# A change to a kernel

A Trainium2 kernel in raw Bass. Each change is traced through the code before it is run; then its result is given, and at the end why.

## The inputs

From the reference program:

~~~python
D_MODEL = 1024
BATCH = 1
SEQ = 1024
DEPTH = 1
DEC_BATCH = 1
DEC_SEQ = 64
PAST_LEN = 512
CHUNK = 64
D_CONV = 1024
CONV_W = 3
N_HEADS = 16
N_KV_HEADS = 4
HEAD_DIM = 64
GQA_GROUP = N_HEADS // N_KV_HEADS
WINDOW = 128
WINDOW_CHUNKS = WINDOW // CHUNK
ROPE_THETA = 10000.0
ATTN_SCALE = HEAD_DIM ** -0.5
N_EXPERTS = 64
TOP_K = 8
N_EXPERT_GROUPS = 8
TOPK_GROUPS = 4
D_EXPERT = 256
D_SHARED = 256
ROUTED_SCALE = 2.5
DISPATCH_BLOCK = 128
EPS = 1e-6
Q_DIM = N_HEADS * HEAD_DIM
KV_DIM = N_KV_HEADS * HEAD_DIM
SPLITS = (D_CONV, D_CONV, D_CONV, Q_DIM, KV_DIM, KV_DIM, D_MODEL, D_MODEL)
D_IN = sum(SPLITS)
kernel_name = 'hybrid_stream_conv_swa_moe_step'
_drawn_inputs = setup_inputs
def setup_inputs(seed: int = 0) -> dict:
    key = jax.random.key(seed)
    ks = jax.random.split(key, 24)
    def nrm(k, shape, s):
        return jax.random.normal(k, shape, jnp.float32) * s
    L = DEPTH
    return {
        'x_prompt': nrm(ks[0], (BATCH, SEQ, D_MODEL), 1.0),
        'x_sample': nrm(ks[1], (DEC_BATCH, DEC_SEQ, D_MODEL), 1.0),
        'cache_k': nrm(ks[2], (L, DEC_BATCH, WINDOW, N_KV_HEADS, HEAD_DIM), 1.0),
        'cache_v': nrm(ks[3], (L, DEC_BATCH, WINDOW, N_KV_HEADS, HEAD_DIM), 1.0),
        'state_conv': nrm(ks[4], (L, DEC_BATCH, CONV_W - 1, D_CONV), 1.0),
        'c_prompt': nrm(ks[5], (BATCH, D_MODEL), 1.0),
        'c_sample': nrm(ks[6], (DEC_BATCH, D_MODEL), 1.0),
        'w_ada': nrm(ks[7], (L, D_MODEL, 6 * D_MODEL), 0.5 * D_MODEL ** -0.5),
        'b_ada': nrm(ks[8], (L, 6 * D_MODEL), 0.02),
        'w_in': nrm(ks[9], (L, D_MODEL, D_IN), D_MODEL ** -0.5),
        'w_conv': nrm(ks[10], (L, CONV_W, D_CONV), CONV_W ** -0.5),
        'w_conv_out': nrm(ks[11], (L, D_CONV, D_MODEL), D_CONV ** -0.5),
        'w_attn_o': nrm(ks[12], (L, Q_DIM, D_MODEL), Q_DIM ** -0.5),
        'attn_sinks': nrm(ks[13], (L, N_HEADS), 0.5),
        'w_mix_out': nrm(ks[14], (L, D_MODEL, D_MODEL), D_MODEL ** -0.5),
        'w_router': nrm(ks[15], (L, D_MODEL, N_EXPERTS), D_MODEL ** -0.5),
        'router_bias': nrm(ks[16], (L, N_EXPERTS), 0.01),
        'w_exp_gate': nrm(ks[17], (L, N_EXPERTS, D_MODEL, D_EXPERT), D_MODEL ** -0.5),
        'w_exp_up': nrm(ks[18], (L, N_EXPERTS, D_MODEL, D_EXPERT), D_MODEL ** -0.5),
        'w_exp_down': nrm(ks[19], (L, N_EXPERTS, D_EXPERT, D_MODEL), D_EXPERT ** -0.5),
        'w_sh_gate': nrm(ks[20], (L, D_MODEL, D_SHARED), D_MODEL ** -0.5),
        'w_sh_up': nrm(ks[21], (L, D_MODEL, D_SHARED), D_MODEL ** -0.5),
        'w_sh_down': nrm(ks[22], (L, D_SHARED, D_MODEL), D_SHARED ** -0.5),
        'final_gain': 1.0 + nrm(ks[23], (D_MODEL,), 0.02),
    }
def setup_inputs(seed=0):
    import zlib
    import numpy as np
    out = dict(_drawn_inputs(seed))
    spreads = {}
    factors = {'attn_sinks': 8.0, 'final_gain': 2.904}
    for name, (base, spread) in spreads.items():
        noise = np.random.default_rng([zlib.crc32(name.encode()), seed]).standard_normal(out[name].shape)
        drawn = base * np.exp(spread * noise) if base else spread * noise
        out[name] = __import__('jax').numpy.asarray(drawn.astype(out[name].dtype))
    for name, factor in factors.items():
        out[name] = (out[name] * factor).astype(out[name].dtype)
    return out
~~~

## The kernel

This version passes the check below. Parts that the changes do not touch are left out, as marked.

~~~python
import numpy as np
import concourse.bass as bass
from concourse import mybir
from contextlib import ExitStack
F32 = mybir.dt.float32
F32R = mybir.dt.float32r
BF16 = mybir.dt.bfloat16
I32 = mybir.dt.int32
ALU = mybir.AluOpType
ACT = mybir.ActivationFunctionType
AX = mybir.AxisListType
P = 128
D = 1024
KT = D // P
# ... lines 15 to 19 left out
CHUNK = 64
WINDOW = 128
NQ, NKV, HD = 16, 4, 64
# ... lines 23 to 36 left out
NCOL = NBP
# ... lines 38 to 83 left out
class Program:
    def __init__(self, nc, I, O):
        self.nc, self.I, self.O = nc, I, O
# ... lines 87 to 89 left out
    def link_of(self, eng, name):
        if name not in self.links:
            self.links[name] = Link(eng, self.kept_sem(f"chain_{name}"))
# ... lines 93 to 98 left out
    def kept_sem(self, name):
        return self.top.enter_context(self.nc.semaphore(name))
# ... lines 101 to 107 left out
    def sb(self, name, shape, dt=F32):
        cm = self.nc.sbuf_tensor(name, shape, dt)
        t = cm.__enter__()
        self.live[name] = cm
        return t
# ... lines 113 to 120 left out
    def load_ahead(self, sp, src, cols, sem):
        sp.dma_start(self.w_ahead[:, :, :], src[:, cols].rearrange("(k p) n -> p k n", p=P)).then_inc(sem, 16)
    def free(self, *names):
        for n in names:
            self.live.pop(n).__exit__(None, None, None)
    def build(self):
        nc = self.nc
        self.live = {}
        with self.top:
# ... lines 130 to 132 left out
            self.mod_rows = nc.dram_tensor("mod_rows", (96, P), F32, kind="Internal").ap()
# ... lines 134 to 136 left out
            self.loaded_con = self.kept_sem("loaded_con")
            self.stored = self.kept_sem("stored")
            self.n_stored = 0
            self.place_w = self.sb("place_w", [P, NCOL])
            self.place_x = self.sb("place_x", [P, NCOL], I32)
            self.blk_ord = self.sb("blk_ord", [1, NBP], I32)
            self.blk_split = self.sb("blk_split", [1, NBP], I32)
# ... lines 144 to 149 stand in the diff
            self.sh_a = shared[:, 0:DSH // P * TOK].rearrange("p (f n) -> p f n", n=TOK)
            self.sh_wd = shared[:, DSH // P * TOK:SHARED].rearrange("p (f n) -> p f n", n=D)
            self.oT_lo = self.cT_hi = self.alias("early_late_r", [P, KT, TOK], F32R)
            early_late = self.sb("early_late", [P, NT * D])
            self.mix_room = early_late[:, SHARED:NT * D]
            self.wqkv = early_late[:, 0:2 * KT * 512].rearrange("p (b k n) -> p b k n", b=2, k=KT)
            self.oT = early_late[:, 0:KT * TOK].rearrange("p (k n) -> p k n", k=KT)
            self.mix_room = early_late[:, SHARED:NT * D]
            self.cv_room = early_late[:, :]
            self.h_lo, self.hT = self.both("hT", [P, KT, TOK])
            self.oT_hi, self.cT = self.both("third", [P, KT, TOK])
            self.qT = self.cT[:, :, :].rearrange("p k n -> p (k n)").rearrange("p (n h q) -> p n h q", n=17, q=CHUNK)
            self.cT_lo, self.h2T = self.oT_hi, self.cT
            self.h_hi, self.mix_w = self.both("fourth", [P, KT, TOK])
            self.w_ahead = self.sb("w_ahead", [P, KT, P])
# ... lines 165 to 168 left out
            self.end_stage()
            self.attention()
# ... lines 171 to 176 stand in the diff
            self.conv_branch()
            self.end_stage()
            self.branch("cv", C_GC, "w_conv_out", self.cT, self.cT_hi, self.cT_lo)
# ... lines 180 to 186 stand in the diff
            self.free("shared_again")
            self.combine()
            self.end_stage()
    def x_rows(self, t):
        return self.I["x_prompt"][0, t * P:(t + 1) * P, :] if t < NT - 1 else self.I["x_sample"][0]
    def front(self):
        nc, I = self.nc, self.I
        S = self.sem
        c_loaded, b_loaded, m_zeroed = S("c_loaded"), S("b_ada_loaded"), S("mrow_zeroed")
        w_ring = [S(f"w_ada_slot{i}") for i in range(4)]
        c_sig, c_silu, ada_step, row_done, mod_t, mod_col, mod_stored = map(
            S, ("c_sig", "c_silu", "ada_step", "ada_row", "mod_t", "mod_col", "mod_stored"))
# ... lines 199 to 204 stand in the diff
        w_ada = I["w_ada"][0].rearrange("(p k) n -> k p n", k=KT)
        hT, mod = self.hT, self.modcol
# ... lines 207 to 209 left out
        with ExitStack() as st:
# ... lines 211 to 222 left out
            tcos, tsin = (self.w_ahead[:, 4 * i:4 * i + 4, :].rearrange("p k n -> p (k n)") for i in range(2))
# ... lines 224 to 233 left out
            NSTEP = 3 * KT
            LATER = range(3, 11)
            with nc.Block() as block:
                @block.sync
                def _(sp):
                    self.clear_old(sp)
                    def step(s):
                        rnd, k = divmod(s, KT)
                        if s >= 4:
                            sp.wait_ge(ada_step, s - 3)
                        sp.dma_start(ring[:, s % 4, :], w_ada[k][:, rnd * 2048:(rnd + 1) * 2048]).then_inc(w_ring[s % 4], 16)
# ... lines 245 to 247 left out
                    for g, c in enumerate(("c_prompt", "c_sample")):
                        sp.dma_start(c_ld[:, g, :], I[c][0].rearrange("(p k) -> p k", k=KT)).then_inc(c_loaded, 16)
# ... lines 250 to 262 stand in the diff
                    O = self.O
                    keep = WINDOW - DEC
                    for o, c in (("sample_k", "cache_k"), ("sample_v", "cache_v")):
                        sp.dma_start(O[o][0, 0, 0:keep].rearrange("w h d -> w (h d)"),
                                     I[c][0, 0, DEC:WINDOW].rearrange("w h d -> w (h d)")).then_inc(self.stored, 16)
                    sp.wait_ge(row_done, 3)
                    rows = self.mod_rows.rearrange("(g r c j) p -> c g r (j p)", g=2, r=3, c=4)
                    for c in range(4):
                        sp.dma_start(rows[c], mrow[32 * c:32 * c + 2, :, :]).then_inc(mod_stored, 16)
                    sp.wait_ge(kst, 2)
                    sp.wait_ge(vst, 2)
                    for g, (ok, ov) in enumerate((("prompt_k", "prompt_v"), ("sample_k", "sample_v"))):
                        a, b = (0, P) if g == 0 else (keep, WINDOW)
                        sp.dma_start(O[ok][0, 0, a:b].rearrange("w h d -> w (h d)"), kkeep[0:b - a, g, :]).then_inc(self.stored, 16)
                        sp.dma_start(O[ov][0, 0, a:b].rearrange("w h d -> w (h d)"), vkeep[0:b - a, g, :]).then_inc(self.stored, 16)
                    self.n_stored += 6
                    sp.wait_ge(self.stored, 16 * self.n_stored)
                    sp.wait_ge(kc, 48)
                    sp.wait_ge(mod_stored, 64)
                @block.gpsimd
# ... lines 283 to 288 stand in the diff
                @block.tensor
                def _(pe):
                    def step(s):
                        rnd, k = divmod(s, KT)
                        pe.wait_ge(w_ring[s % 4], 16 * (s // 4 + 1))
                        if rnd and k == 0:
                            pe.wait_ge(row_done, rnd)
                        for c in range(4):
                            last = pe.matmul(pm[32 * c:32 * c + 32, :], cT[:, k, :], ring[:, s % 4, c * 512:(c + 1) * 512],
                                             start=(k == 0), stop=(k == KT - 1))
                        last.then_inc(ada_step, 1)
# ... lines 300 to 319 left out
                    for s in range(KT):
                        step(s)
# ... lines 322 to 357 left out
                def _(dve):
                    link = self.link_of(dve, "dve")
                    def norm(t):
                        R = rows_of(t)
                        dve.wait_ge(sq, t + 1)
                        dve.tensor_scalar(m[:R, t:t + 1], ss[:R, t:t + 1], 1.0 / D, EPS, ALU.mult, ALU.add).then_inc(ms, 1)
# ... lines 364 to 367 left out
                        dve.tensor_scalar(xn[:R, t % 2, :], x[:R, t % 3, :], ri[:R, t:t + 1], None,
                                          ALU.mult).then_inc(xn_ready, 1)
# ... lines 370 to 378 left out
                    def row(rnd):
                        dve.wait_ge(ada_step, (rnd + 1) * KT)
                        dve.scalar_tensor_tensor(mrow[:, rnd, :], pm[:, :], one[:, rnd:rnd + 1], mrow[:, rnd, :],
                                                 ALU.add, ALU.add).then_inc(row_done, 1)
                    def rope(u):
# ... lines 384 to 390 left out
                        src, tc, ts = halves(pp[u % 2]), halves(tcos), halves(tsin)
# ... lines 392 to 398 left out
                        for half, sign in enumerate((ALU.subtract, ALU.add)):
# ... lines 400 to 402 left out
                            else:
                                dst = rot[:R, u % 2, :].rearrange("p (h w s d) -> p h w s d", w=2, s=2, d=HALF)[:, :, :, half, :]
                                a, b = (v[:, :, half, :].unsqueeze(2).to_broadcast([R, nh, 2, HALF]) for v in (tc, ts))
# ... lines 406 to 418 left out
                    dve.tensor_tensor(cT[:, :, 0:2].rearrange("p k g -> p g k"), c_ld[:, :, :], c_sg[:, :, :],
                                      ALU.mult).then_inc(c_silu, 1)
# ... lines 421 to 433 left out
                    for u in range(NU):
# ... lines 435 to 437 left out
                        if u + 4 < NT:
                            norm(u + 4)
# ... lines 440 to 445 stand in the diff
                    bias = I["b_ada"][0].rearrange("(r c n) -> c r n", r=3, c=4)
                    for c in range(4):
                        act.dma_start(mrow[32 * c:32 * c + 2, :, :], bias[c].partition_broadcast(2)).then_inc(b_loaded, 16)
                    act.dma_start(self.con[:, :], I["con"]).then_inc(self.loaded_con, 16)
# ... lines 450 to 459 left out
                    def evac(t):
# ... lines 461 to 463 left out
                        for k in range(4):
                            last = act.activation(hT[:, k, t * P:t * P + R], npt[:, 0, k * P:k * P + R],
# ... lines 466 to 468 left out
                    def values(u):
# ... lines 470 to 475 left out
                        if t < NT - 1:
                            act.copy(V2[:, 2 * t, :], v)
                            if t:
                                act.copy(V2[CHUNK:P, 2 * t - 1, :], v[0:CHUNK])
                            last = act.copy(V2[0:CHUNK, 2 * t + 1, :], v[CHUNK:P])
                        else:
                            last = act.copy(V2[0:CHUNK, 18, :], v)
                        last.then_inc(v_ev, 1)
                    def heads(u):
# ... lines 485 to 487 left out
                        if cb < 2:
                            for c in range(R // CHUNK):
                                last = act.copy(qT[:, 2 * t + c, cb * 4:cb * 4 + 4, :], pt[u % 2][:, :, c * CHUNK:(c + 1) * CHUNK])
# ... lines 491 to 509 left out
                    heads(NU - 1)
                    act.wait_ge(q_t, NU + 1)
                    act.copy(kT[:, :, SEQ:SEQ + WINDOW], pt[NU % 2][:, :, :]).then_inc(q_ev, 1)
# ... lines 513 to 520 stand in the diff
        hT, hs = self.hT, (self.h_hi, self.h_lo)
        kT, qT, V2, oT = self.kT, self.qT, self.V2, self.oT
        units = [(n, hf) for n in range(17) for hf in range(2)]
        def keys(n):
            if n == 16:
                return SEQ, WINDOW, DEC, 16, 18
            if n == 0:
                return 0, CHUNK, 0, 0, None
            if n == 1:
                return 0, P, 0, 0, None
            return (n - 2) * CHUNK, P, CHUNK, n - 2, n
# ... lines 532 to 540 stand in the diff
            es = sb("at_es", [P, 2, 4])
            rs = sb("at_rs", [P, 2, 4])
            z = sb("at_z", [P, 2, 4])
# ... lines 544 to 546 left out
            pt2 = sb("at_pt2", [CHUNK, 2, 512])
            sc = [ps(f"at_s{i}", [P, 2, 512]) for i in range(2)]
            p1 = ps("at_p1", [P, 512])
            p2 = ps("at_p2", [CHUNK, 512])
            po = [ps(f"at_po{i}", [P, 512]) for i in range(2)]
            with nc.Block() as block:
# ... lines 553 to 561 stand in the diff
                        pool.tensor_copy(hs[0][:, k, :], hT[:, k, :]).then_inc(h_hi_done, 1)
                @block.tensor
                def _(pe):
                    def scores(u):
                        n, hf = units[u]
                        ks, a, b, _, _ = keys(n)
                        if u >= 2:
                            pe.wait_ge(sexp, u - 1)
                        for i in (0, 2, 1, 3):
                            half, g = slice(i // 2 * HD, i // 2 * HD + HD), hf * 2 + i % 2
                            last = pe.matmul(sc[u % 2][:, i // 2, (i % 2) * 192:(i % 2) * 192 + a + b],
                                             qT[half, n, 2 * g:2 * g + 2, :], kT[half, g, ks:ks + a + b],
                                             start=True, stop=True)
                        last.then_inc(sc_done, 1)
                    def transposes(u):
                        n, hf = units[u]
                        _, a, b, _, _ = keys(n)
                        pe.wait_ge(pn, u + 1)
                        if u:
                            pe.wait_ge(ev, u)
# ... lines 582 to 586 left out
                        last.then_inc(t1d, 1)
                    def values(u):
                        n, hf = units[u]
                        _, a, b, va, vb = keys(n)
                        pe.wait_ge(ev, u + 1)
                        if u >= 2:
                            pe.wait_ge(oev, u - 1)
                        for g in range(2):
                            kv = (hf * 2 + g) * HD
                            for at, keys_n, w in ((va, a, pt1), (vb, b, pt2)):
                                for half in range(2 if keys_n else 0):
                                    i = half * 2 + g
                                    last = pe.matmul(po[u % 2][half * HD:half * HD + HD, g * P:g * P + P], V2[0:keys_n, at, kv:kv + HD],
                                                     w[0:keys_n, u % 2, i * P:(i + 1) * P], start=(w is pt1), stop=(w is pt2 or b == 0))
                        last.then_inc(od, 1)
# ... lines 602 to 607 left out
                            values(u - 1)
                        transposes(u)
                    values(len(units) - 1)
# ... lines 611 to 623 stand in the diff
                        b2 = u % 2
                        dve.wait_ge(sc_done, u + 1)
                        v = sc[b2][:, :, 0:384].rearrange("p b (a k) -> p b a k", a=2)[:, :, :, 0:a + b]
                        link(dve.tensor_reduce(m[:, b2, :].rearrange("p (b a) -> p b a", b=2), v, AX.X, ALU.max))
                        link(dve.scalar_tensor_tensor(nm[:, b2, :], m[:, b2, :], -SCALE, nsink[:, hf * 4:hf * 4 + 4], ALU.mult, ALU.min))
                        dve.tensor_tensor(ds_[:, b2, :], sink[:, hf * 4:hf * 4 + 4], nm[:, b2, :], ALU.add).then_inc(mx, 1)
                    def tail(u):
# ... lines 631 to 633 left out
                        dve.wait_ge(sexp, u + 1)
                        link(dve.tensor_tensor(z[:, b2, :], rs[:, b2, :], es[:, b2, :], ALU.add))
                        link(dve.reciprocal(rz[:, b2, :], z[:, b2, :]))
                        dve.tensor_tensor(pr[:, b2, :, 0:a + b], pr[:, b2, :, 0:a + b],
                                          rz[:, b2, :].unsqueeze(2).to_broadcast([P, 4, a + b]), ALU.mult).then_inc(pn, 1)
                    def split_h(k):
                        dve.wait_ge(h_hi_done, k + 1)
                        dve.tensor_tensor(hs[1][:, k, :], hT[:, k, :], hs[0][:, k, :].bitcast(F32), ALU.subtract).then_inc(h_lo_done, 1)
# ... lines 642 to 650 left out
                def _(act):
                    link = self.link_of(act, "act")
                    def exps(u):
# ... lines 654 to 656 left out
                        act.wait_ge(mx, u + 1)
                        if u >= 2:
                            act.wait_ge(t1d, u - 1)
# ... lines 660 to 663 left out
                        last.then_inc(sexp, 1)
                    def evac(u):
                        n, hf = units[u]
                        _, a, b, _, _ = keys(n)
                        act.wait_ge(t1d, u + 1)
                        if u >= 2:
                            act.wait_ge(od, u - 1)
# ... lines 671 to 673 left out
                        last.then_inc(ev, 1)
                    def out(u):
                        n, hf = units[u]
                        act.wait_ge(od, u + 1)
                        act.copy(oT[:, hf * 4:hf * 4 + 4, n * CHUNK:(n + 1) * CHUNK],
                                 po[u % 2][:, 0:4 * CHUNK].rearrange("p (j q) -> p j q", q=CHUNK)).then_inc(oev, 1)
# ... lines 680 to 688 left out
    def conv_branch(self):
        nc, I, O = self.nc, self.I, self.O
        S = self.sem
# ... lines 692 to 699 stand in the diff
        h = (self.h_hi, self.h_lo)
        PASSES = ((0, 0), (0, 1), (1, 0))
        with ExitStack() as st:
            sb = lambda n, s, d=F32: st.enter_context(nc.sbuf_tensor(n, s, d))
            ps = lambda n, s, d=F32: st.enter_context(nc.psum_tensor(n, s, d))
# ... lines 705 to 712 stand in the diff
            acc = sb("cv_acc", [P, LEN - 2])
            tail = sb("cv_tail", [P, 32])
            ph = [ps(f"cv_ph{i}", [P, 4, 512]) for i in range(2)]
            COLS = (C_C, C_X, C_B)
            def pieces(half):
                p = ph[half]
# ... lines 719 to 721 left out
                return ap.rearrange("p (c n) -> p c n", n=CH) if n == 3 * CH else ap
            with nc.Block() as block:
# ... lines 724 to 731 stand in the diff
                        sp.dma_start(w[jj % 3][:, :, :], w_in[:, cols].rearrange("(k p) n -> p k n", p=P)).then_inc(w_loaded[jj % 3], 16)
                    for jj in range(1, 3):
                        load(0, jj)
                    def step(i, jjs):
                        for jj in jjs:
                            sp.wait_ge(w_lo, i * 6 + (jj + 1))
                            load(i, jj + 3)
                    with sp.Fori(0, KT // 2 - 1) as i:
                        step(i, range(6))
                    step(KT // 2 - 1, range(3))
                    sp.wait_ge(w_lo, 3 * KT - 2)
                    self.load_ahead(sp, w_in, slice(C_GC, C_GC + P), self.branch_w["cv"])
                    sp.wait_ge(tail_ev, 1)
# ... lines 745 to 751 stand in the diff
                    pe.transpose(ph[0][:, 0, 0:40], rows[:, :], self.ident[0:40, 0:40]).then_inc(st_t, 1)
                    pe.wait_ge(st_ev, 1)
                    with pe.Fori(0, KT // 2) as i:
                        for s in range(2):
                            before = ((x_read, 0, 2), (b_read, 0, 2), (c_read, 1, 0)) if s == 0 else \
                                     ((x_read, 1, 2), (b_read, 1, 2), (c_read, 2, 0))
                            for x in range(3):
# ... lines 759 to 768 left out
                                last.then_inc(job, 1)
                    pe.wait_ge(tail_ready, 1)
                    pe.transpose(ph[0][0:32, 0, 0:P], tail[:, :], self.ident).then_inc(tail_t, 1)
                @block.scalar
                def _(act):
# ... lines 774 to 776 left out
                    def step(i, last):
                        for jj in range(6):
                            s = jj // 3
                            act.wait_ge(job, i * 6 + (jj + 1))
                            if jj % 3 == 0:
                                act.wait_ge(x_read, i * 2 + (s + 1))
                                act.copy(cb[s][:, :].rearrange("p (c n) -> p c n", n=CH), ph[(3 * s) % 2][:, :, 0:CH]).then_inc(c_read, 1)
                            if jj < 3 or not last:
                                split(i, jj + 3)
# ... lines 786 to 788 left out
                    with act.Fori(0, KT // 2 - 1) as i:
                        step(i, False)
                    step(KT // 2 - 1, True)
                    act.wait_ge(tail_t, 1)
                    act.copy(trow[:, :], ph[0][0:32, 0, 0:P]).then_inc(tail_ev, 1)
                @block.vector
                def _(dve):
                    own = S("cv_dve_link")
                    dve.sem_inc(x_read, 2)
# ... lines 798 to 808 stand in the diff
                                          ALU.subtract).then_inc(w_lo, 1)
# ... lines 810 to 815 stand in the diff
                            count[0] += 1
                            ins.then_inc(own, 1)
                            dve.wait_ge(own, i * PER + count[0])
                        for s in range(2):
                            m = i * 2 + s
                            if s == 0 or not last_step:
                                split(i, 3 * s + 3)
                            link(dve.tensor_copy(u[s][:, SEQ + 2:SEQ + 4],
                                                 wst[:, 24:40].rearrange("p (j k) -> p j k", k=KT)[:, :, bass.ds(m, 1)].rearrange("p j k -> p (j k)")))
                            dve.wait_ge(job, i * 6 + (3 * s + 2))
                            dve.wait_ge(c_read, i * 2 + (s + 1))
                            for at, pv, a, b in pieces((3 * s + 1) % 2):
                                last = dve.tensor_tensor(cut(u[s][:, at + 2:at + 2 + b - a], b - a), cut(cb[s][:, a:b], b - a), pv, ALU.mult)
                            last.then_inc(x_read, 1)
                            dve.wait_ge(x_read, i * 2 + (s + 3))
                            if s == 0 or not last_step:
                                split(i, 3 * s + 4)
                            n = LEN - 2
                            link(dve.tensor_scalar(acc[:, :], u[s][:, 0:n], wst[:, bass.ds(m, 1)], None, ALU.mult))
                            link(dve.scalar_tensor_tensor(acc[:, :], u[s][:, 1:1 + n], wst[:, bass.ds(m + 8, 1)], acc[:, :], ALU.mult, ALU.add))
                            link(dve.scalar_tensor_tensor(acc[:, :], u[s][:, 2:2 + n], wst[:, bass.ds(m + 16, 1)], acc[:, :], ALU.mult, ALU.add))
                            for g, at in enumerate((SEQ, SEQ + DEC + 2)):
                                link(dve.tensor_copy(tail[:, g * 16:g * 16 + 16].rearrange("p (j k) -> p j k", k=KT)[:, :, bass.ds(m, 1)].rearrange("p j k -> p (j k)"),
                                                u[s][:, at:at + 2]))
                            dve.wait_ge(job, i * 6 + (3 * s + 3))
                            for at, pv, a, b in pieces((3 * s + 2) % 2):
                                dst = cT[:, :, a:b][:, bass.ds(m, 1), :].rearrange("p k n -> p (k n)")
                                last = dve.tensor_tensor(cut(dst, b - a), cut(acc[:, at:at + b - a], b - a), pv, ALU.mult)
                            last.then_inc(b_read, 1)
                            dve.wait_ge(b_read, i * 2 + (s + 3))
                            if s == 0 or not last_step:
                                split(i, 3 * s + 5)
                            link(dve.tensor_copy(acc[:, 0:2], u[s][:, 0:2]))
                        assert count[0] - 2 == PER, count
                    with dve.Fori(0, KT // 2 - 1) as i:
                        step(i, False)
                    step(KT // 2 - 1, True)
                    dve.engine_nop()
                    dve.sem_inc(tail_ready, 1)
    def branch(self, name, gate_at, out_name, x32, x_hi, x_lo):
        nc, I = self.nc, self.I
        S = self.sem
        first = name == "at"
        loaded = self.branch_w[name]
# ... lines 860 to 866 stand in the diff
            self.mix_x = v[:, 6 * D:8 * D].rearrange("p (t n) -> p t n", t=2)
            self.mix_bc_loaded, self.mix_w_loaded = self.kept_sem("mx_bc"), self.kept_sem("mx_w")
            self.mix_x_loaded = [self.kept_sem(f"mx_x{i}") for i in range(2)]
# ... lines 870 to 872 left out
        mT, w = self.mT, self.w_ahead
        with ExitStack() as st:
# ... lines 875 to 879 left out
            with nc.Block() as block:
                @block.sync
                def _(sp):
                    self.clear_old(sp)
                    def load(o, i):
# ... lines 885 to 890 stand in the diff
                        sp.wait_ge(w_lo, i * 2 + 2)
                        load(0, i + 1)
                    sp.wait_ge(w_lo, KT * 2 - 1)
                    load(1, KT - 1)
                    if first:
                        sp.wait_ge(w_lo, KT * 2)
                        self.load_ahead(sp, I["w_in"][0], slice(C_C, C_C + P), self.conv_w)
                    else:
                        sp.wait_ge(job, KT * 2 - 1)
                        sp.dma_start(self.mix_w[:, :, 0:D], I["w_mix_out"][0].rearrange("(k p) n -> p k n", p=P)).then_inc(self.mix_w_loaded, 16)
                        for g in range(2):
                            for n, v in enumerate((G1, SH2, SC2)):
                                at = (g * 48 + v * 8) * P
# ... lines 904 to 909 stand in the diff
                        for o, (v, read) in enumerate(((h, sig), (x, y))):
                            pe.wait_ge(read, i + 1)
# ... lines 912 to 920 left out
                            last.then_inc(job, 1)
                @block.scalar
                def _(act):
# ... lines 924 to 926 left out
                    def step(i, last):
                        act.wait_ge(job, i * 2 + 1)
                        act.wait_ge(y, i + 1)
                        act.activation(t[:, :, :], ph[0][:, :, 0:CH], ACT.Sigmoid).then_inc(sig, 1)
                        if not last:
                            split(0, i + 1)
                            act.wait_ge(job, i * 2 + 2)
                            split(1, i + 1)
# ... lines 935 to 939 left out
                    with act.Fori(0, KT - 1) as i:
                        step(i, False)
                    step(KT - 1, True)
                @block.vector
                def _(dve):
# ... lines 945 to 948 left out
                    def step(i, last):
                        if not last:
                            split(0, i + 1)
                        dve.wait_ge(job, i * 2 + 2)
                        dve.wait_ge(sig, i + 2)
                        dst = mT[:, bass.ds(i, 1), :].rearrange("p k (c n) -> p (k c) n", n=CH)
                        if first:
                            dve.tensor_tensor(dst, t[:, :, :], ph[1][:, :, 0:CH], ALU.mult).then_inc(y, 1)
                        else:
                            dve.tensor_tensor(t[:, :, :], t[:, :, :], ph[1][:, :, 0:CH], ALU.mult).then_inc(summed, 1)
                            dve.wait_ge(summed, i + 1)
                            dve.tensor_tensor(dst, dst, t[:, :, :], ALU.add).then_inc(y, 1)
                        if not last:
                            split(1, i + 1)
# ... lines 963 to 971 left out
    def mix_and_route(self):
        nc, I = self.nc, self.I
        S = self.sem
# ... lines 975 to 984 left out
        con, mT, h2T = self.con, self.mT, self.h2T
# ... lines 986 to 989 left out
        NF = DSH // P
        units = [(c, f) for c in range(NCH) for f in range(NF)]
        EACH = NT * TOPK // (len(units) - 2)
        with ExitStack() as st:
# ... lines 994 to 1058 left out
            ptb, small = pl[0][:, 0:NCOL], pl[1]
# ... lines 1060 to 1069 left out
            with nc.Block() as block:
                @block.sync
                def _(sp):
                    self.clear_old(sp)
                    sp.dma_start(wr[:, :, :], I["w_router"][0].rearrange("(k p) n -> p k n", p=P)).then_inc(wr_loaded, 16)
                    sp.dma_start(bias[:, :], I["router_bias"][0].partition_broadcast(P)).then_inc(bias_l, 16)
# ... lines 1076 to 1085 left out
                    for t in range(NT):
# ... lines 1087 to 1092 left out
                        if t == 2:
                            for dst, n in ((wg, "w_sh_gate"), (wu, "w_sh_up"), (wdn, "w_sh_down")):
                                sp.dma_start(dst[:, :, :], I[n][0].rearrange("(k p) n -> p k n", p=P)).then_inc(sh_loaded, 16)
# ... lines 1096 to 1225 left out
                def _(dve):
                    link = self.link_of(dve, "dve")
                    def norm(t):
# ... lines 1229 to 1239 left out
                        dve.tensor_scalar(m[:R, t:t + 1], ss[:R, t:t + 1], 1.0 / D, EPS, ALU.mult, ALU.add).then_inc(ms, 1)
# ... lines 1241 to 1247 left out
                    def choose(t):
# ... lines 1249 to 1269 left out
                        dve.tensor_scalar(v, v, rsum[:, t:t + 1], ROUTED_SCALE, ALU.mult, ALU.mult).then_inc(chosen, 1)
# ... lines 1271 to 1273 left out
                    def silu(q):
                        c, f = units[q]
                        dve.wait_ge(sh_sig, q + 1)
                        dve.tensor_tensor(s_[:, q % 2, :], s_[:, q % 2, :], ph(q)[:, 0, 0:CH], ALU.mult).then_inc(sh_gated, 1)
                        dve.wait_ge(sh_gated, q + 1)
                        dve.tensor_tensor(a_[:, f, c * CH:(c + 1) * CH], s_[:, q % 2, :], ph(q)[:, 1, 0:CH], ALU.mult).then_inc(sh_done, 1)
# ... lines 1280 to 1337 left out
                    def one_hot(n):
# ... lines 1339 to 1341 left out
                        dve.tensor_scalar(hc[:, n % RING, :], con[:, C_IC:C_IC + NCOL], hif[:, n:n + 1],
                                          con[:, C_VAL + n:C_VAL + n + 1], ALU.is_equal, ALU.mult).then_inc(hot, 1)
# ... lines 1344 to 1363 left out
    def experts(self):
        nc, I = self.nc, self.I
        S = self.sem
        NF = DE // P
        w_loaded = [S(f"ex_w{i}") for i in range(3)]
        rows_gathered, y_stored = ([self.kept_sem(f"ex_{n}{i}") for i in range(2)] for n in ("rows_gathered", "y_stored"))
# ... lines 1370 to 1384 left out
        with ExitStack() as st:
# ... lines 1386 to 1397 left out
            hT = [sb(f"ex_hT_{n}", [P, NF, P], F32R) for n in ("hi", "lo")]
# ... lines 1399 to 1425 left out
            with nc.Block() as block:
                @block.sync
                def _(sp):
# ... lines 1429 to 1431 left out
                    def load(p, e, slot):
                        src = srcs[p][bass.ds(e, 1)].rearrange("e (p k) n -> p (e k n)", p=P)
# ... lines 1434 to 1437 left out
                        sp.dma_start(dst, src).then_inc(w_loaded[p], 16)
# ... lines 1439 to 1441 left out
                    first, second = expert(0), expert(1)
# ... lines 1443 to 1523 left out
                def _(pe):
                    m = pairs_of(pe)
                    def rows(o, landed, lo_value):
# ... lines 1527 to 1581 left out
                    def step(b, next_rows=None):
                        ordinal = table(pe, self.blk_ord, b + 1, NE - 1)
                        gates(b + 1, ordinal, ordinal % 2)
                        if next_rows is not None:
                            rows(*next_rows)
                        downs(b, pe.snap(before, min_val=0, max_val=NE - 1))
                        pe.reg_mov(before, ordinal)
                        hiddens(b + 1)
# ... lines 1590 to 1595 left out
                def _(act):
# ... lines 1597 to 1618 left out
                    def hiddens(b):
                        act.wait_ge(h_transposed, b + 1)
                        act.copy(hT[0][:, :, :], ph[:, :, :]).then_inc(h_hi, 1)
# ... lines 1622 to 1645 left out
                    def step(o, b, landed, last=False):
                        sigmoid(b + 1)
                        if not last:
                            columns(b + 2)
                            later = table(act, self.blk_split, b + 2, NE - 1)
                            with act.If(later >= 1):
                                split_gu(later, later % 2)
                        y_out(o, b, landed)
                        hiddens(b + 1)
                        if not last:
                            following = table(act, self.blk_split, b + 1, NE - 1)
                            with act.If(following >= 1):
                                split_dn(following, following % 2)
# ... lines 1659 to 1664 left out
                def _(dve):
# ... lines 1666 to 1681 left out
                    def silu(b):
                        dve.wait_ge(sig_done, b + 1)
                        dve.wait_ge(weights, b + 1)
                        dve.scalar_tensor_tensor(s_[:, :], s_[:, :], place_w[:, bass.ds(b, 1)], pgu[:, 0:DE],
                                                 ALU.mult, ALU.mult).then_inc(silu_done, 1)
                        dve.wait_ge(silu_done, b + 1)
                        dve.tensor_tensor(s_[:, :], s_[:, :], pgu[:, DE:2 * DE], ALU.mult).then_inc(hidden, 1)
                    def hiddens(b):
                        dve.wait_ge(h_hi, b + 1)
                        dve.tensor_tensor(hT[1][:, :, :], ph[:, :, :], hT[0][:, :, :].bitcast(F32), ALU.subtract).then_inc(h_lo, 1)
# ... lines 1692 to 1704 left out
                    def step(b, last=False):
                        silu(b + 1)
                        if not last:
                            columns(b + 2)
                            later = table(dve, self.blk_split, b + 2, NE - 1)
                            with dve.If(later >= 1):
                                split_gu(later, later % 2)
                        hiddens(b + 1)
                        if not last:
                            following = table(dve, self.blk_split, b + 1, NE - 1)
                            with dve.If(following >= 1):
                                split_dn(following, following % 2)
# ... lines 1717 to 1720 left out
    def combine(self):
        nc, I, O = self.nc, self.I, self.O
        S = self.sem
# ... lines 1724 to 1729 left out
        with ExitStack() as st:
# ... lines 1731 to 1738 left out
            with nc.Block() as block:
                @block.sync
                def _(sp):
                    self.clear_old(sp)
                    def gate_rows(g):
                        at = (g * 48 + G2 * 8) * P
                        sp.dma_start(g2b[:, g, :], flat[at:at + D].partition_broadcast(P)).then_inc(g2_loaded[g], 16)
                    gate_rows(0)
                    for t in range(NT):
                        R = rows_of(t)
                        if t == 1:
                            sp.dma_start(gain[:, :], I["final_gain"].partition_broadcast(P)).then_inc(gl, 16)
# ... lines 1751 to 1763 left out
                def _(dve):
                    link = self.link_of(dve, "dve")
                    def out(t):
# ... lines 1767 to 1772 left out
                        dve.scalar_tensor_tensor(o[:R, t % 2, :], x2[:R, t, :], ri[:R, t:t + 1], gain[:R, :], ALU.mult, ALU.mult).then_inc(o_ready, 1)
                    for t in range(NT):
# ... lines 1775 to 1779 left out
                        dve.tensor_tensor(v, v, g2b[:R, g, :], ALU.mult).then_inc(gated, 1)
# ... lines 1781 to 1786 left out
                        dve.tensor_scalar(m[:R, t:t + 1], ss[:R, t:t + 1], 1.0 / D, EPS, ALU.mult, ALU.add).then_inc(ms, 1)
# ... lines 1788 to 1822 left out
~~~

## The check

Each version is built for the chip and then run in the instruction-level simulator with its race detector on. The run must end, and the outputs must be finite and agree with the reference within bounds. A version can fail by a data race, a semaphore race, a deadlock, NaN or inf, wrong values, a read of memory that it has not written, or a refusal by the build. The simulator fills memory that was never written with NaN and refuses most reads of bytes that still belong to an earlier tile.

## Change 1, to the kernel above

~~~diff
--- before.py
+++ after.py
@@ -144,6 +144,7 @@
             self.ord_e = self.sb("ord_e", [1, NE], I32)
             self.blk_e = self.sb("blk_e", [1, NBP], I32)
             self.n_pairs = self.sb("n_pairs", [1, 1], I32)
+            self.sinks = self.sb("sinks", [P, 16 + NQ])
             SHARED = DSH // P * (TOK + D)
             self.cv_split = self.alias("cv_split", [P, 8, D], F32R)[:, 2:8, :]
             shared = self.alias("shared", [P, SHARED], F32)
@@ -171,6 +172,7 @@
             self.end_stage()
             self.free("V2", "kT")
             self.hot = self.alias("hot", [P, 16, P + NCOL], F32R)
+            self.cv_small = self.sb("cv_small", [P, 2, P])
             self.mT = self.sb("mT", [P, KT, TOK])
             self.branch("at", C_GA, "w_attn_o", self.oT, self.oT_hi, self.oT_lo)
             self.end_stage()
@@ -180,7 +182,7 @@
             self.end_stage()
             self.mix_and_route()
             self.end_stage()
-            self.free("mT", "w_ahead", "fourth", "third", "hT", "early_late")
+            self.free("mT", "cv_small", "w_ahead", "fourth", "third", "hT", "early_late")
             self.sb("shared_again", [P, SHARED])
             self.experts()
             self.end_stage()
@@ -199,6 +201,7 @@
         x_loaded = [self.kept_sem(f"x_loaded{i}") for i in range(3)]
         sq, ms, rt, xn_ready, xt, ev_a, ev_v = map(S, ("n1_sq", "n1_ms", "n1_root", "n1_xn", "n1_xt", "n1_ev_act", "n1_ev_dve"))
         w_loaded = [S(f"wq_loaded{i}") for i in range(2)]
+        sink_loaded = S("sink_loaded")
         proj, rot_done, roped, q_t, q_ev, v_ev, kc, kst, vst = map(
             S, ("qkv_proj", "qkv_read", "qkv_roped", "qkv_t", "qkv_ev", "qkv_v_ev", "kcache", "k_tail", "v_tail"))
         w_in = I["w_in"][0]
@@ -250,13 +253,16 @@
                     for s in range(KT):
                         step(s)
                     projection(0)
+                    for s in range(KT, KT + 4):
+                        step(s)
                     projection(1)
-                    for s in range(KT, NSTEP - 2):
+                    for s in range(KT + 4, NSTEP - 2):
                         step(s)
                     sp.wait_ge(proj, NT)
                     projection(2)
                     for s in range(NSTEP - 2, NSTEP):
                         step(s)
+                    sp.dma_start(self.sinks[:, 16:16 + NQ], I["attn_sinks"][0].partition_broadcast(P)).then_inc(sink_loaded, 16)
                     for twin in range(2):
                         sp.dma_start(kc_ld[:, :, twin, :], I["cache_k"][0, 0]).then_inc(kc, 16)
                     sp.dma_start(V2[:, 16, :], I["cache_v"][0, 0].rearrange("w h d -> w (h d)")).then_inc(kc, 16)
@@ -283,6 +289,8 @@
                 def _(pool):
                     for t in range(NT):
                         R = rows_of(t)
+                        if t == 1:
+                            pool.wait_ge(ada_step, KT - 2)
                         if t >= 3:
                             pool.wait_ge(xn_ready, t - 2)
                         pool.dma_start(x[:R, t % 3, :], self.x_rows(t)).then_inc(x_loaded[t % 3], 16)
@@ -440,6 +448,13 @@
                         for rnd, end in ((1, LATER[3]), (2, LATER[7])):
                             if u == end:
                                 row(rnd)
+                    dve.wait_ge(sink_loaded, 16)
+                    for h in range(2):
+                        half = slice(h * CHUNK, (h + 1) * CHUNK)
+                        by_set = self.sinks[half, 16:16 + NQ].rearrange("q (f g h p) -> q f p g h", f=2, g=2, h=2)[:, :, :, :, h]
+                        last = dve.tensor_copy(self.sinks[half, 0:8].rearrange("q (f p g) -> q f p g", f=2, p=2), by_set)
+                    link(last)
+                    dve.tensor_scalar(self.sinks[:, 8:16], self.sinks[:, 0:8], -1.0, None, ALU.mult)
                 @block.scalar
                 def _(act):
                     act.wait_ge(m_zeroed, 1)
@@ -513,8 +528,8 @@
     def attention(self):
         nc, I = self.nc, self.I
         S = self.sem
-        sk, sc_done, mx, sexp, pn, t1d, ev, od, oev = map(
-            S, ("sink_loaded", "at_scores", "at_max", "at_exp", "at_probs", "at_t", "at_ev",
+        sc_done, mx, sexp, pn, t1d, ev, od, oev = map(
+            S, ("at_scores", "at_max", "at_exp", "at_probs", "at_t", "at_ev",
                 "at_o", "at_oev"))
         h_hi_done, h_lo_done = S("h_hi"), S("h_lo")
         self.branch_w = {"at": self.kept_sem("mg_at_w"), "cv": self.kept_sem("mg_cv_w")}
@@ -532,9 +547,7 @@
         with ExitStack() as st:
             sb = lambda n, s, d=F32: st.enter_context(nc.sbuf_tensor(n, s, d))
             ps = lambda n, s, d=F32: st.enter_context(nc.psum_tensor(n, s, d))
-            sink_ld = sb("sink_ld", [P, NQ])
-            sink = sb("sink", [P, 8])
-            nsink = sb("nsink", [P, 8])
+            sink, nsink = self.sinks[:, 0:8], self.sinks[:, 8:16]
             m = sb("at_m", [P, 2, 4])
             nm = sb("at_nm", [P, 2, 4])
             ds_ = sb("at_ds", [P, 2, 4])
@@ -553,9 +566,7 @@
                 @block.sync
                 def _(sp):
                     self.clear_old(sp)
-                    sp.dma_start(sink_ld[:, :], I["attn_sinks"][0].partition_broadcast(P)).then_inc(sk, 16)
                     self.load_ahead(sp, I["w_in"][0], slice(C_GA, C_GA + P), self.branch_w["at"])
-                    sp.wait_ge(sk, 16)
                 @block.gpsimd
                 def _(pool):
                     for k in range(KT):
@@ -611,13 +622,6 @@
                 @block.vector
                 def _(dve):
                     link = self.link_of(dve, "dve")
-                    dve.wait_ge(sk, 16)
-                    for h in range(2):
-                        half = slice(h * CHUNK, (h + 1) * CHUNK)
-                        by_set = sink_ld[half, :].rearrange("q (f g h p) -> q f p g h", f=2, g=2, h=2)[:, :, :, :, h]
-                        last = dve.tensor_copy(sink[half, :].rearrange("q (f p g) -> q f p g", f=2, p=2), by_set)
-                    link(last)
-                    link(dve.tensor_scalar(nsink[:, :], sink[:, :], -1.0, None, ALU.mult))
                     def head(u):
                         n, hf = units[u]
                         _, a, b, _, _ = keys(n)
@@ -692,8 +696,9 @@
         LEN = SEQ + DEC + 4
         w_in = I["w_in"][0]
         w_loaded = [self.conv_w, S("cv_w1"), S("cv_w2")]
-        small, job, c_read, x_read, b_read, st_t, st_ev, tail_ready, tail_t, tail_ev = map(
-            S, ("cv_small", "cv_job", "cv_c_read", "cv_x_read", "cv_b_read", "cv_state_t", "cv_state_ev",
+        small = self.conv_small
+        job, c_read, x_read, b_read, st_t, st_ev, tail_ready, tail_t, tail_ev = map(
+            S, ("cv_job", "cv_c_read", "cv_x_read", "cv_b_read", "cv_state_t", "cv_state_ev",
                 "cv_tail_ready", "cv_tail_t", "cv_tail_ev"))
         w_hi, w_lo = S("cv_w_hi"), S("cv_w_lo")
         cT = self.cT
@@ -705,8 +710,7 @@
             piece = lambda i: self.cv_room[:, i * D:(i + 1) * D].rearrange("p (k n) -> p k n", k=KT)
             w = [self.w_ahead, piece(0), piece(1)]
             wp = [[self.cv_split[:, 2 * i + j, :].rearrange("p (k n) -> p k n", k=KT) for j in range(2)] for i in range(3)]
-            rows = piece(8)[0:40, 0, :]
-            trow = piece(8)[0:32, 1, :]
+            rows, trow = self.cv_small[0:40, 0, :], self.cv_small[0:32, 1, :]
             wst = sb("cv_wst", [P, 40])
             cb = [sb(f"cv_c{i}", [P, TOK]) for i in range(2)]
             u = [sb(f"cv_u{i}", [P, LEN]) for i in range(2)]
@@ -724,8 +728,6 @@
                 @block.sync
                 def _(sp):
                     self.clear_old(sp)
-                    sp.dma_start(rows[0:24, :], I["w_conv"][0].rearrange("i (k p) -> (i k) p", p=P)).then_inc(small, 16)
-                    sp.dma_start(rows[24:40, :], I["state_conv"][0, 0].rearrange("i (k p) -> (i k) p", p=P)).then_inc(small, 16)
                     def load(i, jj):
                         at = COLS[jj % 3] + jj // 3 * P
                         cols = slice(at, at + P) if isinstance(i, int) and i == 0 else bass.ds(i * 256 + at, P)
@@ -745,7 +747,6 @@
                     for g, o in enumerate(("prompt_conv", "sample_conv")):
                         sp.dma_start(O[o][0, 0].rearrange("i (k p) -> (i k) p", p=P), trow[g * 16:(g + 1) * 16, :]).then_inc(self.stored, 16)
                     self.n_stored += 2
-                    sp.wait_ge(self.stored, 16 * self.n_stored)
                 @block.tensor
                 def _(pe):
                     pe.wait_ge(small, 32)
@@ -798,11 +799,7 @@
                     dve.sem_inc(b_read, 2)
                     dve.wait_ge(st_t, 1)
                     dve.tensor_copy(wst[:, :], ph[0][:, 0, 0:40]).then_inc(st_ev, 1)
-                    dve.wait_ge(st_ev, 1)
-                    for s in range(2):
-                        dve.memset(u[s][:, :], 0.0).then_inc(own, 1)
                     PER = 14
-                    dve.wait_ge(own, 2)
                     def split(i, jj):
                         dve.wait_ge(w_hi, i * 6 + (jj + 1))
                         dve.tensor_tensor(wp[jj % 3][1][:, :, :], w[jj % 3][:, :, :], wp[jj % 3][0][:, :, :].bitcast(F32),
@@ -810,6 +807,10 @@
                     split(0, 0)
                     split(0, 1)
                     split(0, 2)
+                    for s in range(2):
+                        dve.memset(u[s][:, :], 0.0).then_inc(own, 1)
+                    dve.wait_ge(own, 2)
+                    dve.wait_ge(st_ev, 1)
                     def step(i, last_step):
                         count = [2]
                         def link(ins):
@@ -860,7 +861,7 @@
         job, sig, y, w_hi, w_lo, x_hi_done, x_lo_done = map(
             S, (f"mg_{name}_{n}" for n in ("job", "sig", "y", "w_hi", "w_lo", "x_hi", "x_lo")))
         if first:
-            self.conv_w = self.kept_sem("cv_w0")
+            self.conv_w, self.conv_small = self.kept_sem("cv_w0"), self.kept_sem("cv_small")
         else:
             v = self.hT[:, :, :].rearrange("p k n -> p (k n)")
             self.mix_bc = v[:, 0:6 * D].rearrange("p (g v n) -> p g v n", g=2, v=3)
@@ -885,6 +886,9 @@
                         src, at = ((I["w_in"][0], gate_at), (I[out_name][0], 0))[o]
                         cols = bass.ds(i * P + at, P) if not isinstance(i, int) else slice(i * P + at, i * P + at + P)
                         sp.dma_start(w[:, :, :], src[:, cols].rearrange("(k p) n -> p k n", p=P)).then_inc(loaded, 16)
+                    if first:
+                        for a, b, src in ((0, 24, I["w_conv"][0]), (24, 40, I["state_conv"][0, 0])):
+                            sp.dma_start(self.cv_small[a:b, 0, :], src.rearrange("i (k p) -> (i k) p", p=P)).then_inc(self.conv_small, 16)
                     with sp.Fori(0, KT - 1) as i:
                         sp.wait_ge(w_lo, i * 2 + 1)
                         load(1, i)
@@ -904,6 +908,7 @@
                                 sp.dma_start(self.mix_bc[:, g, n, :], flat[at:at + D].partition_broadcast(P)).then_inc(self.mix_bc_loaded, 16)
                         for tile in range(2):
                             sp.dma_start(self.mix_x[:, tile, :], self.x_rows(tile)).then_inc(self.mix_x_loaded[tile], 16)
+                        sp.wait_ge(self.stored, 16 * self.n_stored)
                 @block.tensor
                 def _(pe):
                     with pe.Fori(0, KT) as i:
~~~

### Trace

1. Hunks in order.
- `self.sinks` [P,32] F32 is added: 128 bytes per partition, kept throughout.
- `self.cv_small` [P,2,P] is added: 1,024 bytes per partition, between the alias `hot` and `mT`. It joins the `free` list.
- `front`: semaphore `sink_loaded`; four ring steps moved ahead of `projection(1)`; a sinks DMA; a gpsimd wait `ada_step >= 6` at t == 1; the sink copies and negation on Vector.
- `attention`: sink DMA, waits, copies and three small buffers removed. `sink` and `nsink` become views of `self.sinks`.
- `conv_branch`: `small` becomes the kept `conv_small`; `rows`/`trow` move from `piece(8)` to `cv_small`; the two loads and the final `stored` wait leave; the `u` memsets and the `st_ev` wait move below the three splits.
- `branch`: "at" issues the two small loads; "cv" ends with the `stored` wait.

2. Ring order on sync. `step(s)` waits `ada_step >= s - 3` for s >= 4. Steps 8 to 11 now precede `projection(1)`, and step 11 waits for 8. Could PE need `projection(1)` before it reaches 8? PE runs `for s in range(KT): step(s)`, which makes eight increments from ring data alone. Each step s needs `w_ring[s % 4] >= 16 * (s // 4 + 1)`: s = 7 needs slot 3 at 32, given by the load that waited for `ada_step >= 4`. So 8 arrives without any projection. Next s = 12 waits for 9, and PE step 8 needs `row_done >= 1` and slot 0 at 48, both independent of `projection(1)`. The last printed waits are unchanged: step 21 needs 18, then `proj >= NT`, then steps 22 and 23. `LATER` is units 3 to 10, so 16 later steps fit two per unit; the first unit of the second projection should be 9, after `projection(1)` was issued. The unit list is left out, but the order still loads block 1 before `proj >= NT` is waited for.

3. Gpsimd wait. Tile 0 loads freely; tiles 1 to 8 wait for `ada_step >= 6`. Does PE step 5 depend on x tile 1? It needs the silu of c (`c_silu`) and ring slots. Vector's `c_silu` instruction stands ahead of the printed unit loop, but lines 406 to 418 before it are left out, and so is the opening of the Scalar and PE programs. No printed line puts a norm of tile 1 before `c_silu`. At t = 3 the further wait is `xn_ready >= 1`, from tile 0, already loaded. No cycle is shown. Only PE increments `ada_step`, one at a time, so the value 6 has a single meaning.

4. Sinks in `front`. Sync writes columns 16 to 31 with `.then_inc(sink_loaded, 16)`, and Vector waits for 16 before reading. One DMA on its own semaphore: the full 16 means landed, as the Trainium skill's page on DMA states. Sync reaches that DMA after step 23, which waits for `ada_step >= 20`; Vector's own wait comes after its last `row(2)`, so neither blocks the other. The copies read columns 16 to 31 and write 0 to 7, disjoint. The view has f, p, g of 2 each on 64 partitions, and each source starts in the same quadrant as its output (0, then 64). The later copy is linked before the negation reads 0 to 7; Vector's queue is strict FIFO and the linked copy is the later one, so its completion covers the first.

5. The negation has no increment, and `attention` reads `sink` and `nsink` with no wait made for it. Is anything between them? The Vector page warns that consecutive instructions do not make a read-after-write safe, so a bare queue order would be a race. Here the block ends and `end_stage()` comes between. Its body is left out. The printed program relies on that boundary for completion elsewhere: Scalar's last `oT` copy increments `oev` to 34, while PE's largest wait is `oev >= 32` (u = 33), and `branch("at", ...)` consumes `oT`. Printed lines therefore point to completion at the boundary, though the barrier itself is unseen. In `attention` the first reader is `nm`, after a linked reduction, later still.

6. `attention` without its waits. The removed `sk` waits guarded only the sink DMA. `load_ahead` still writes `w_ahead` after the stage boundary that ends the use of `tcos` and `tsin`. Nothing writes `self.sinks` again.

7. `cv_small` placement. V2 and kT are freed after `self.end_stage()`, so their last readers have ended. `hot` is aliased just before, so presumably it now overlays `cv_small` and the head of `mT` instead of `mT` alone. Is `cv_small` dead when `hot` is written? `hot` looks like the one-hot ring of `mix_and_route` (`hc[:, n % RING, :]`); the last use of `cv_small` is the pair of `stored` DMAs from `trow`. `branch("cv")` ends with `sp.wait_ge(self.stored, 16 * self.n_stored)`, with `n_stored` 6 + 2 = 8 at that point in tracing, so 128. That precedes the stage end, which closes it. Moving `mT` up 1,024 bytes relative to `hot` only reduces their overlap. The free order `mT`, `cv_small`, `w_ahead` is last-in first-out.

8. Small loads. `branch("at")` writes partitions 0 to 23 and 24 to 39 of slot 0: 24 and 16 rows, matching `(i k)` = 3·8 and 2·8. Two DMAs share one semaphore, but PE waits for 32, the full total, so no partial value is used. The semaphore is kept, so `clear_old` in conv should not touch it; it is created in the `first` arm before conv reads the attribute. Slot 1 (`trow`) is written by Scalar after `tail_t`, and sync reads it after `tail_ev`. During `branch("cv")` nothing writes `cv_small`, while `cT_hi` overlays `early_late`; `trow` no longer lies there, so dropping the conv wait exposes nothing.

9. Conv Vector reorder. `wst` is written with `st_ev` += 1; `split(0,0..2)` touch only `w` and `wp` and increment `w_lo`. The two memsets bring `own` to 2, then both waits stand before `step`. `count = [2]`: first link waits for 3, and trip 1 starts at 14 + 3 = 17, consistent with 14 increments per trip. The memsets have no earlier reader in the block. For the transpose's bank PE waits for `st_ev`, which is issued before the splits, so the bank is released as before. Sync's first `w_lo >= 1` comes sooner than before.

10. Space. Growth is 128 bytes, less the removed attention buffers, plus 1,024 bytes from "at" to `mix_and_route`. The hidden allocations prevent a total. The tensor and the semaphore both carry the name `cv_small`; they are different kinds of object, and no printed line shows a shared name table.

11. Weighing. No printed order produces a cycle, an unguarded access or a changed value. The riskiest new access is the read of `nsink` in `attention` after the unsignalled negation, closed by the block end and `end_stage()`. The remaining risks are SBUF space in `mix_and_route` and the unseen start of the `front` engines against the gpsimd wait. The forecast is a pass.

Verdict before the run: it passes the check (chance of passing: 83 in 100).

### Result

The version passed the check. It also gave the right result on a Trainium2 chip.

## Why change 1 passed

A near version failed with a data race:

~~~text
RaceCondition: Single-core race (core 0)
WRITE(early_late) without proper synchronization with prior op WRITE(cv_split) which is Activation instruction #431, but this WRITE is only synchronized with Activation instructions through #430. The current op is SDMA packets on HWDGE queue of SP (qSPDynamicHW) engines 0,1,2,3,4,5,6,7,8,9,10,11,12,13,14,15 (#63 on engine 0).
Prior Instruction I-4336 : ACT TensorCopy wait:S[cv_w0]>=16 out=[dt.float32r@cv_split_set+2048:[[8192, 128], [1, 1024]]] in=[dt.float32@w_ahead_set:[[1024, 128], [1, 1024]]]  update:S[cv_w_hi]++1
[cut]
~~~

From that version to this one:

~~~diff
--- before.py
+++ after.py
@@ -145,4 +145,5 @@
             self.blk_e = self.sb("blk_e", [1, NBP], I32)
             self.n_pairs = self.sb("n_pairs", [1, 1], I32)
+            self.sinks = self.sb("sinks", [P, 16 + NQ])
             SHARED = DSH // P * (TOK + D)
             self.cv_split = self.alias("cv_split", [P, 8, D], F32R)[:, 2:8, :]
@@ -150,5 +151,4 @@
             self.sh_a = shared[:, 0:DSH // P * TOK].rearrange("p (f n) -> p f n", n=TOK)
             self.sh_wd = shared[:, DSH // P * TOK:SHARED].rearrange("p (f n) -> p f n", n=D)
-            self.sinks = self.sb("sinks", [P, 16 + NQ])
             self.oT_lo = self.cT_hi = self.alias("early_late_r", [P, KT, TOK], F32R)
             early_late = self.sb("early_late", [P, NT * D])
~~~

The easiest place to break was where `self.sinks` is allocated. The code uses `cv_split` and `early_late` as one region. `piece(0)` and `piece(1)` are columns 0 to 2047 of `early_late`, and `cv_split` is used from row 2, element 2048. They are disjoint when both names start at the same address, and they overlap as soon as `early_late` starts slightly above `cv_split`. `self.sb("sinks", [P, 16 + NQ])` now stands before the aliases, so `early_late` is the next buffer allocated after them. The body of `alias` is left out, but the message supports this reading.

In the near version the same line stood between those aliases and `self.sb("early_late", [P, NT * D])`. It moved `early_late` up by 32 floats (128 bytes), so `piece(1)` covered elements 1056 to 2079 of `cv_split` and shared 2048 to 2079 with `wp[0][0]`. The message names that write: `out=[dt.float32r@cv_split_set+2048`, read from `w_ahead` after `S[cv_w0]>=16`. The other side is a write of `early_late` by the SP queue, likely `load(0, 2)`. `for jj in range(1, 3): load(0, jj)` has no wait, since disjoint buffers need none.

The deciding rule comes from the code: the aliases must share `early_late`'s base.

The trace in hindsight. The forecast was right, but no step decided the real risk. Step 1 gives the size of `self.sinks`, and step 7 weighs allocation next to an alias only for `hot`. Whether `sinks` separates `cv_split` and `shared` from `early_late` was never asked.

Step 2 is false in "eight increments from ring data alone": the matmuls also read `cT`, which needs `c_silu`, as step 3 says.

Steps 2, 3, 5, 7 and 10 rest partly on left-out lines: the unit list, the engine openings, `end_stage()`, the alias body and the space total. The result settles that the build finds room and accepts the two `cv_small` names, that the gpsimd wait does not deadlock, and that the detector sees the `nsink` read as ordered.

To carry over. When a persistent buffer is added among aliases that overlay a later allocation, check whether it falls between an alias and that allocation. Then recompute which slices of the two names remain disjoint.
